# A change to a kernel

A Trainium2 kernel in raw Bass for eight cores. Each change is traced through the code before it is run; then its result is given, and at the end why.

## The inputs

From the reference program:

~~~python
D_MODEL = 1024
BATCH = 16
SEQ = 2048
DEPTH = 1
EPS = 1e-6
POOL_WINDOWS = (2, 4, 8, 16)
N_POOL_GROUPS = len(POOL_WINDOWS)
POOL_WIDTH = D_MODEL // 2
POOL_GC = POOL_WIDTH // N_POOL_GROUPS
HEAD_DIM = 64
N_Q_HEADS = (D_MODEL // 2) // HEAD_DIM
N_KV_HEADS = 2
GROUP = N_Q_HEADS // N_KV_HEADS
ATTN_WIDTH = N_Q_HEADS * HEAD_DIM
KV_WIDTH = N_KV_HEADS * HEAD_DIM
WINDOW = 128
BLOCK = 128
NEG_INF = -1e30
ROPE_THETA = 500000.0
ROT_DIM = HEAD_DIM // 4
N_BRANCHES = 2
GATE_WIDTH = N_BRANCHES * D_MODEL
IN_SPLITS = (POOL_WIDTH, POOL_WIDTH + ATTN_WIDTH, POOL_WIDTH + ATTN_WIDTH + KV_WIDTH,
             POOL_WIDTH + ATTN_WIDTH + 2 * KV_WIDTH)
IN_WIDTH = POOL_WIDTH + ATTN_WIDTH + 2 * KV_WIDTH + GATE_WIDTH
D_FF = 4 * D_MODEL
def setup_inputs(seed: int = 0) -> dict:
    key = jax.random.key(seed)
    ks = jax.random.split(key, 16)
    nrm = jax.random.normal
    f32 = jnp.float32
    def gain(k):
        return 1.0 + 0.1 * nrm(k, (DEPTH, D_MODEL), f32)
    return {
        "x": nrm(ks[0], (BATCH, SEQ, D_MODEL), f32),
        "g_mix_pre": gain(ks[1]),
        "w_in": nrm(ks[2], (DEPTH, D_MODEL, IN_WIDTH), f32) * D_MODEL ** -0.5,
        "b_in": 0.02 * nrm(ks[3], (DEPTH, IN_WIDTH), f32),
        "w_pool": nrm(ks[4], (DEPTH, N_POOL_GROUPS, POOL_GC, POOL_GC), f32) * POOL_GC ** -0.5,
        "pool_scale": 1.0 + 0.1 * nrm(ks[5], (DEPTH, POOL_WIDTH), f32),
        "attn_sinks": 0.5 * nrm(ks[6], (DEPTH, N_Q_HEADS), f32),
        "w_branch_pool": nrm(ks[7], (DEPTH, POOL_WIDTH, D_MODEL), f32) * POOL_WIDTH ** -0.5,
        "w_branch_attn": nrm(ks[8], (DEPTH, ATTN_WIDTH, D_MODEL), f32) * ATTN_WIDTH ** -0.5,
        "w_out": nrm(ks[9], (DEPTH, D_MODEL, D_MODEL), f32) * D_MODEL ** -0.5,
        "g_mix_post": gain(ks[10]),
        "g_mlp_pre": gain(ks[11]),
        "w_up": nrm(ks[12], (DEPTH, D_MODEL, D_FF), f32) * D_MODEL ** -0.5,
        "w_down": nrm(ks[13], (DEPTH, D_FF, D_MODEL), f32) * D_FF ** -0.5,
        "g_mlp_post": gain(ks[14]),
    }
~~~

## The kernel

This version passes the check below. Parts that the changes do not touch are left out, as marked.

~~~python
import contextlib
import numpy as np
import concourse.bass as bass
import concourse.mybir as mybir
from concourse.bass_utils import run_bass_kernel_spmd
F32 = mybir.dt.float32
BF16 = mybir.dt.bfloat16
I32 = mybir.dt.int32
AF = mybir.ActivationFunctionType
ALU = mybir.AluOpType
AX = mybir.AxisListType
NCORES = 8
D = 1024
SEQ = 2048
DFF = 4096
TOK_PER_CORE = 2 * SEQ
T = 512
NT = TOK_PER_CORE // T
LAST = NT - 1
EPS = 1e-6
ROPE_THETA = 500000.0
MAGIC = 12582912.0
FAR = 1e30
ENGINE_EVENTS = (
# ... lines 25 to 28 left out
class Events:
    def __init__(self, known):
        self.known = known
        self.seen = {}
        self.value = {}
        self.sem = {}
    def inc(self, sem, *key, by=1):
        self.value[sem] = self.value.get(sem, 0) + by
        self.seen[(sem,) + key] = (sem, self.value[sem])
        return self.sem[sem], by
    def same(self, sem, *key, as_):
        self.seen[(sem,) + key] = self.seen[as_]
    def ge(self, sem, *key):
        name, value = self.known[(sem,) + key] if self.known is not None else ("c_dve", 1)
        return self.sem[name], value
def build_once(known):
# ... lines 45 to 47 left out
    inc, same, ge = ev.inc, ev.same, ev.ge
    def din(name, shape):
        return nc.dram_tensor(name, shape, F32, kind="ExternalInput").ap()
# ... lines 51 to 66 left out
    y_d = nc.dram_tensor("y", [TOK_PER_CORE, D], F32, kind="ExternalOutput").ap()
    def scratch(name, shape, dt):
        return nc.dram_tensor(name, shape, dt, kind="Internal").ap()
# ... lines 70 to 76 left out
    def at(name, shape, dt, offset):
        n = 4 if dt in (F32, I32) else 2
        for d in shape[1:]:
            n *= d
        end[0] = max(end[0], offset + n)
        return nc.alloc_sbuf_tensor_at(name, shape, dt, offset=offset)
    place = [base]
    def sb(name, shape, dt):
        t = at(name, shape, dt, place[0])
        place[0] = (end[0] + 31) // 32 * 32
        return t
    zone_up = place[0]
    wqkv = sb("wqkv", [128, 8, 768], BF16)
    wu = sb("wu", [128, 8, 512], BF16)
    xin = sb("xin", [128, 2, 1024], F32)
# ... lines 92 to 100 left out
    ptp = sb("ptp", [128, 4, 128], BF16)
    vb = sb("vb", [128, 8, 128], BF16)
    place[0] = zone_up + 65536
    zone_mix = place[0]
    wmix = sb("wmix", [128, 8, 3072], BF16)
    wqkv_f = at("wqkv_f", [128, 8, 768], F32, zone_mix + 6144)
    wu_f = at("wu_f", [128, 8, 512], F32, zone_mix + 5 * 6144)
    zone_dn = zone_mix + 32768
# ... lines 109 to 123 left out
    zone_rl = place[0]
    bqkv = sb("bqkv", [128, 768], F32)
    cost = sb("cost", [128, 16, 8], F32)
    sint = sb("sint", [128, 16, 8], F32)
# ... lines 128 to 162 left out
    pa = es.enter_context(nc.psum_tensor("pa", [128, 1024], F32))
    pb = es.enter_context(nc.psum_tensor("pb", [128, 1024], F32))
    ps = es.enter_context(nc.psum_tensor("ps", [128, 2, 2, 256], F32))
    pt = es.enter_context(nc.psum_tensor("pt", [128, 512], F32))
    pv = es.enter_context(nc.psum_tensor("pv", [128, 512], F32))
    ps_bank = [ps[:, n, :, :].rearrange("p a b -> p (a b)") for n in range(2)]
    bank = [pa[:, 0:512], pa[:, 512:1024], pb[:, 0:512], pb[:, 512:1024], ps_bank[0], ps_bank[1], pt[:], pv[:]]
    def bank16(h):
        return bank[h].bitcast(BF16).rearrange("p (j n) -> p j n", j=8)
    pt16 = bank16(6)
    ps_alt = pa[:, :].rearrange("p (k g n) -> p k g n", k=2, g=2)
    tmpn = gt[:].rearrange("p a b n -> p a (b n)")
    diffs = (diff_even, diff_odd)
    wpoolf = gt[:, 0, 0, :].rearrange("p (g c) -> p g c", g=4)
    for name in ENGINE_EVENTS:
        ev.sem[name] = es.enter_context(nc.semaphore(name))
    dma_events = ["c_gpre", "c_qkv", "c_sink", "c_small", "c_gains", "w_qkv0", "w_qkv1", "w_u", "w_out", "gpost2"]
    dma_events += ["w_mix%d" % f for f in range(8)] + ["cast%d" % c for c in range(16)] + ["wl%d" % c for c in range(16)]
    dma_events += ["xl0", "xl1", "xl2", "xl3", "hst0", "hst1", "rl0", "rl1", "xs0", "xs1", "hs0", "hs1", "xb0", "xb1", "xb2", "ys0", "ys1", "ys2"]
    dma_events += ["ht%d" % n for n in range(12)] + ["h2t%d" % n for n in range(8)]
    for name in dma_events:
        ev.sem[name] = es.enter_context(nc.semaphore("d_" + name))
    PRE, POST, MLP, FF = range(4)
    def stat(kind, t, b, n):
        c = ((kind * 2 + t % 2) * 4 + b) * 4 + n
        return stats[:, c:c + 1]
    NM, SUM, REC = range(3)
    def small(hs, n):
        return att[:, hs % 2, n, :]
    def of_half(t8, h):
        return t8.rearrange("p (kv h g) -> p h kv g", kv=2, h=2)[:, h, :, :]
    def normed(a, hs):
        return ("pn_first" if a == 0 else "pn", a, hs)
    def block(a, hs):
        return (a % 4) * 4 + hs // 2
    def rows(n, b):
        r0 = n * T + b * 128
        return slice(r0, r0 + 128)
    def x_buffer(n, b):
        return xres[:, b % 2, :] if n < 2 and b >= 2 else xin[:, b % 2, :]
    def x_loaded(n, b):
        return "xl%d" % (b if n < 2 else b % 2)
    def score_bank(a, hs):
        return 0 if a == 0 and hs % 2 == 1 else 4
    def scores_of(a, hs):
        return ps_alt if score_bank(a, hs) == 0 else ps
    def score_part(a, hs, c0, c1):
        return scores_of(a, hs)[:, :, :, c0:c1].rearrange("p a b n -> p (a b) n")
    def key_columns(gb):
        return slice((15 - gb) * 128, (16 - gb) * 128)
    def h_bank(n, b):
        return (4, 5, 7, 6)[b] if n == 0 else 2
    def in_bank(n, c):
        return 2 + c % 2 if n == 0 else 4 + c % 2
    def wo_pair(t, b):
        return 0 if t < LAST - 1 or (b + LAST - t) % 2 == 0 else 2
    def sync_program(sp):
        def const(out, in_, sem, key=""):
            with nc.allow_non_contiguous_dma(reason="small constant load"):
                sp.dma_start(out=out, in_=in_).then_inc(*inc(sem, key, by=16))
        def load_x(n, b):
            if n == 1 or n == 2 and b < 2:
                sp.wait_ge(*ge("h", n - 1, b))
            elif n >= 2:
                sp.wait_ge(*ge("h", *divmod(n * 4 + b - 2, 4)))
            sp.dma_start(out=x_buffer(n, b), in_=x_d[rows(n, b), :]).then_inc(*inc(x_loaded(n, b), n, b, by=16))
        def norm_out(n, b):
            sp.wait_ge(*ge("h", n, b))
            sp.dma_start(out=h_d[rows(n, b), :], in_=htok[:, b % 2, :]).then_inc(*inc("hst%d" % (b % 2), n, b, by=16))
            if n * 4 + b + 2 < NT * 4:
                load_x(*divmod(n * 4 + b + 2, 4))
        def norm_back(n, b):
            sp.wait_ge(*ge("hst%d" % (b % 2), n, b))
            if n >= 3 and b == 0:
                sp.wait_ge(*ge("ga_mm", n - 3, 7))
            s = n % 3
            sp.dma_start_transpose(out=hT[:, s, :, b * 128:(b + 1) * 128], in_=h_d[rows(n, b), :]).then_inc(
                *inc("ht%d" % (s * 4 + b), n, b, by=16))
        def load_res(t, b):
            if t > 0 or b >= 2:
                before = divmod(t * 4 + b - 2, 4)
                sp.wait_ge(*ge("xs%d" % (b % 2), *before))
                sp.wait_ge(*ge("h2", *before))
            else:
                sp.wait_ge(*ge("h", 1, 2 + b))
            sp.dma_start(out=xres[:, b % 2, :], in_=x_d[rows(t, b), :]).then_inc(*inc("rl%d" % (b % 2), t, b, by=16))
        def store_x1(t, b):
            sp.wait_ge(*ge("x1", t, b))
            sp.dma_start(out=x1_d[rows(t, b), :], in_=xres[:, b % 2, :]).then_inc(*inc("xs%d" % (b % 2), t, b, by=16))
        def store_h2(t, b):
            sp.wait_ge(*ge("h2", t, b))
            sp.dma_start(out=h2_d[rows(t, b), :], in_=h2b[:, b % 2, :]).then_inc(*inc("hs%d" % (b % 2), t, b, by=16))
        def load_up(c):
            sp.wait_ge(*ge("cast%d" % c, 1))
            sp.dma_start(out=wup[:, 4 * c:4 * c + 4, :, :].rearrange("p j k n -> p j (k n)"),
                         in_=s_wup[4 * c:4 * c + 4].rearrange("j p n -> p j n")).then_inc(*inc("wl%d" % c, by=16))
        def load_dn(c):
            sp.wait_ge(*ge("cast%d" % (8 + c), 1))
            sp.dma_start(out=wdn[:, 4 * c:4 * c + 4, :],
                         in_=s_wdn[4 * c:4 * c + 4].rearrange("j p n -> p j n")).then_inc(*inc("wl%d" % (8 + c), by=16))
        def load_h2T(t):
            for b in range(4):
                sp.wait_ge(*ge("hs%d" % (b % 2), t, b))
                sp.dma_start_transpose(out=h2T[:, t % 2, :, b * 128:(b + 1) * 128], in_=h2_d[rows(t, b), :]).then_inc(
                    *inc("h2t%d" % ((t % 2) * 4 + b), t, by=16))
        load_x(0, 0)
        const(gpre[:], g_mix_pre.partition_broadcast(128), "c_gpre")
        for half in range(2):
            sp.dma_start(out=wqkv_f[:, half * 4:half * 4 + 4, :], in_=w_qkv[:, half * 4:half * 4 + 4, :]).then_inc(*inc("w_qkv%d" % half, by=16))
        load_x(0, 1)
        const(bqkv[:], b_qkv.partition_broadcast(128), "c_qkv")
        const(sink8[:], attn_sinks.partition_broadcast(128), "c_sink")
        load_x(0, 2)
        load_x(0, 3)
        sp.dma_start(out=wu_f[:], in_=w_u).then_inc(*inc("w_u", by=16))
        const(bug[:], b_ug, "c_small", "bug")
        const(pscale[:], pool_scale, "c_small", "pscale")
        const(wpoolf, w_pool, "c_small")
        for b in range(4):
            load_x(1, b)
        for b in range(2):
            load_x(2, b)
        for b in range(2):
            load_res(0, b)
        const(gpost[:], g_mix_post.partition_broadcast(128), "c_gains", "post")
        const(gpre2[:], g_mlp_pre.partition_broadcast(128), "c_gains")
        for t in range(-1, NT):
            if t == LAST:
                store_h2(t - 1, 1)
                load_res(t - 1, 3)
                store_x1(t - 1, 2)
            if t >= 1:
                store_x1(t - 1, 3)
                store_h2(t - 1, 2)
# ... lines 297 to 347 left out
        sp.dma_start(out=gpost2[:], in_=g_mlp_post.partition_broadcast(128)).then_inc(*inc("gpost2", by=16))
# ... lines 349 to 368 left out
            for b in range(4):
                n = t * 4 + b
                if t == LAST and b == 3:
                    for half in range(2):
                        cols = slice(half * 512, (half + 1) * 512)
                        sp.wait_ge(*ge("y_last", half))
                        sp.dma_start(out=y_d[rows(t, b), cols], in_=xb[:, n % 3, cols]).then_inc(*inc("ys%d" % (n % 3), n, by=16))
                    break
                sp.wait_ge(*ge("y", t, b))
                sp.dma_start(out=y_d[rows(t, b), :], in_=xb[:, n % 3, :]).then_inc(*inc("ys%d" % (n % 3), n, by=16))
                if n + 3 < NT * 4:
                    load_xb(*divmod(n + 3, 4))
        for n in range(NT * 4 - 3, NT * 4):
            sp.wait_ge(*ge("ys%d" % (n % 3), n))
    def tensor_program(pe):
        freed_by = {}
        def take(h, *released):
            if h in freed_by:
                pe.wait_ge(*ge(*freed_by[h]))
            freed_by[h] = released
        def qkv(n, b):
            take(2, "qkvp", n, b, 2)
            take(3, "qkvp", n, b, 2)
            pe.wait_ge(*(ge("hTc", n, b) if n < 2 else ge("ht%d" % (n % 3 * 4 + b), n, b)))
            for k in range(8):
                if n == 0 and b == 0 and k % 4 == 0:
                    pe.wait_ge(*ge("c_dve", "wqkv", k // 4))
                lhsT = hT[:, n % 3, k, b * 128:(b + 1) * 128]
                pe.matmul(pb[:, 0:512], lhsT=lhsT, rhs=wqkv[:, k, 0:512], start=k == 0, stop=k == 7)
                m = pe.matmul(pb[:, 512:768], lhsT=lhsT, rhs=wqkv[:, k, 512:768], start=k == 0, stop=k == 7)
            m.then_inc(*inc("qkv_mm", n, b))
        def h_transposes(n, b):
            h = h_bank(n, b)
            take(h, "hTc", n, b)
            pe.wait_ge(*ge("h", n, b))
            for k in range(8):
                m = pe.transpose(bank16(h)[:, k, :], htok[:, b % 2, k * 128:(k + 1) * 128], ident[:])
            m.then_inc(*inc("h_tr", n, b))
        def qk_transposes(n, b):
            take(6, "qkev", n, b, 1)
            pe.wait_ge(*ge("rope", n, b, 3))
            pe.wait_ge(*ge("qkvp", n, b, 2))
            for g in range(5):
                m = pe.transpose(pt16[:, g, :], qkb[:, b % 2, g * 128:(g + 1) * 128], ident[:])
            m.then_inc(*inc("qk_tr", n, b))
        def pool_in(n, c):
            take(in_bank(n, c), "u", n, c)
            if c == 0:
                for b in range(1, 4):
                    pe.wait_ge(*(ge("hTc", n, b) if n < 2 else ge("ht%d" % (n % 3 * 4 + b), n, b)))
                if n == 0:
                    pe.wait_ge(*ge("c_dve", "wu"))
            for k in range(8):
                m = pe.matmul(bank[in_bank(n, c)], lhsT=wu[:, k, c * 128:(c + 1) * 128], rhs=hT[:, n % 3, k, :], start=k == 0, stop=k == 7)
            m.then_inc(*inc("u_mm", n, c))
        def fuse(fo):
            take(0, "fused", fo)
            if fo == 0:
                pe.wait_ge(*ge("c_dve", "wpool"))
            for g in range(4):
                m = pe.matmul(bank[0][:, g * 128:(g + 1) * 128], lhsT=wpool[:, g, :],
                              rhs=wmix[:, fo, 2048 + g * 128:2048 + (g + 1) * 128], start=True, stop=True)
            m.then_inc(*inc("fuse_mm", fo))
        def scores(a, hs):
            tb, h = divmod(hs, 2)
            gb = block(a, hs)
            f = score_bank(a, hs)
            take(f, "ex", a, hs, 3)
            take(f + 1, "ex", a, hs, 3)
            s = scores_of(a, hs)
            pe.wait_ge(*ge("qkev", a, tb, 1))
            for g2 in range(2):
                for kv in range(2):
                    r0 = kv * 64
                    lhsT = qT[r0:r0 + 64, tb, 2 * h + g2, :]
                    if gb > 0:
                        m = pe.matmul(s[:, kv, g2, :], lhsT=lhsT, rhs=kT[r0:r0 + 64, (15 - gb) * 128:(17 - gb) * 128],
                                      start=True, stop=True, tile_position=(r0, 0))
                    else:
# ... lines 448 to 451 left out
        def prob_transposes(a, hs):
            take(6, "ptm", a, hs, 1)
            pe.wait_ge(*ge(*normed(a, hs)))
            for j in range(4):
                m = pe.transpose(pt16[:, j, :], pn[:, j, :], ident[:])
            m.then_inc(*inc("pt_mm", a, hs))
        def values(a, hs):
            h = hs % 2
            gb = block(a, hs)
            take(7, "yat", a, hs)
            pe.wait_ge(*ge("ptm", a, hs, 1))
            parts = ([(ptp, (gb - 1) % 8)] if gb > 0 else []) + [(ptc, gb % 8)]
            for n, (probs, ks) in enumerate(parts):
                for kv in range(2):
                    r0 = kv * 64
                    m = pe.matmul(pv[r0:r0 + 64, h * 256:(h + 1) * 256], lhsT=vb[:, ks, r0:r0 + 64],
                                  rhs=probs[:, 2 * kv:2 * kv + 2, :].rearrange("p j q -> p (j q)"),
                                  start=n == 0, stop=n == len(parts) - 1, tile_position=(0, r0))
                    if n == len(parts) - 1:
                        m.then_inc(*inc("pv_mm", a, hs) if kv == 1 else inc("pv_mm", a, hs, 0))
        def gate(t, fo, i):
            name = ("gp", "ga")[i]
            take(2 + i, name, t, fo)
            if t == 0 and i == (1 if fo < 2 else 0):
                pe.wait_ge(*ge("w_mix%d" % fo))
            for k in range(8):
                c0 = (k * 2 + i) * 128
                m = pe.matmul(bank[2 + i], lhsT=wmix[:, fo, c0:c0 + 128], rhs=hT[:, t % 3, k, :], start=k == 0, stop=k == 7)
            m.then_inc(*inc(name + "_mm", t, fo))
        def branch(t, fo, i):
            name = ("bp_mm", "ba_mm")[i]
            take(i, "t12", t, fo, i)
            if fo == 0 and i == 0:
                pe.wait_ge(*ge("diff", t, 3))
# ... lines 486 to 494 left out
        def mix_out(t, b):
            f = wo_pair(t, b)
            two = pa if f == 0 else pb
            take(f, "mixn", t, b)
            take(f + 1, "mixn", t, b)
            if t == 0 and b == 0:
                pe.wait_ge(*ge("w_out", 4))
            for k in range(8):
                if b == 0:
                    pe.wait_ge(*ge("merged", t, k))
                lhsT = merged[:, k, b * 128:(b + 1) * 128]
                pe.matmul(two[:, 0:512], lhsT=lhsT, rhs=wout[:, k, 0:512], start=k == 0, stop=k == 7)
                m = pe.matmul(two[:, 512:1024], lhsT=lhsT, rhs=wout[:, k, 512:1024], start=k == 0, stop=k == 7)
            m.then_inc(*inc("wo_mm", t, b))
        pe.wait_ge(*ge("c_dve", "ident"))
        h_transposes(0, 0)
        qkv(0, 0)
        h_transposes(0, 1)
        qkv(0, 1)
        qk_transposes(0, 0)
        scores(0, 0)
        h_transposes(0, 2)
        qk_transposes(0, 1)
        scores(0, 1)
        qkv(0, 2)
        h_transposes(0, 3)
        qkv(0, 3)
        qk_transposes(0, 2)
        prob_transposes(0, 0)
# ... lines 524 to 614 left out
    def scalar_program(sc):
        def pre_square(n, b):
            sc.wait_ge(*ge(x_loaded(n, b), n, b))
            if n > 0 or b >= 2:
                before = divmod(n * 4 + b - 2, 4)
                sc.wait_ge(*(ge("h_tr", *before) if before[0] < 2 else ge("hst%d" % (b % 2), *before)))
            sc.activation(out=htok[:, b % 2, :], in_=x_buffer(n, b), func=AF.Square, scale=1.0 / 32.0,
                          accum_out=stat(PRE, n, b, 0)).then_inc(*inc("presq", n, b))
        def copy_hT(n, b):
            sc.wait_ge(*ge("h_tr", n, b))
            sc.copy(out=hT[:, n, :, b * 128:(b + 1) * 128], in_=bank16(h_bank(n, b))).then_inc(*inc("hTc", n, b))
        def pool_in(n, c):
            sc.wait_ge(*ge("u_mm", n, c))
            if n > 0:
                sc.wait_ge(*ge("diff", n - 1, c))
                sc.wait_ge(*ge("halo", n - 1))
            sc.activation(out=up[:, c, 16:528], in_=bank[in_bank(n, c)], func=AF.Identity, bias=bug[:, c:c + 1]).then_inc(*inc("u", n, c))
        def qk_evict(n, b):
            gb = (n % 4) * 4 + b
            sc.wait_ge(*ge("qk_tr", n, b))
            if n > 0:
                sc.wait_ge(*ge("s_mm", n - 1, 2 * b + 1, 1))
            sc.activation(out=qT[:, b, :, :], in_=pt16[:, 0:4, :], func=AF.Copy, scale=-0.125).then_inc(*inc("qkev", n, b, 0))
            sc.copy(out=kT[:, key_columns(gb)], in_=pt16[:, 4, :]).then_inc(*inc("qkev", n, b, 1))
        def gate(t, fo, i):
            name = ("gp", "ga")[i]
            sc.wait_ge(*ge(name + "_mm", t, fo))
            if fo >= 2:
                sc.wait_ge(*ge("merged", t, fo - 2))
            elif t > 0:
                sc.wait_ge(*ge("x1", t - 1, 2 + fo))
            sc.activation(out=gt[:, fo % 2, i, :], in_=bank[2 + i], func=AF.Tanh, scale=0.5,
                          bias=bug[:, 4 + i * 8 + fo:5 + i * 8 + fo]).then_inc(*inc(name, t, fo))
        def exps(a, hs):
            sc.wait_ge(*ge("nm", a, hs))
            if a > 0 or hs > 0:
                sc.wait_ge(*ge(*normed(*divmod(a * 8 + hs - 1, 8))))
            for j in range(4):
                sc.activation(out=prob[:, j, 0:129], in_=score_part(a, hs, 0, 129)[:, j, :], func=AF.Exp, scale=-1.0,
                              bias=small(hs, NM)[:, j:j + 1], accum_out=small(hs, SUM)[:, j:j + 1]).then_inc(*inc("ex", a, hs, j))
        def prob_norm(a, hs):
            sc.wait_ge(*ge("rec", a, hs))
            sc.wait_ge(*ge("pt_mm", *divmod(a * 8 + hs - 1, 8)))
            for j in range(4):
                m = sc.activation(out=pn[:, j, :], in_=prob[:, j, 0:128], func=AF.Copy, scale=small(hs, REC)[:, j:j + 1])
            m.then_inc(*inc("pn", a, hs))
        def values(a, hs):
            tb, h = divmod(hs, 2)
            sc.wait_ge(*ge("pv_mm", a, hs))
            if a >= 2 and hs == 0:
                sc.wait_ge(*ge("ba_mm", a - 2, 7))
            sc.copy(out=yattn[:, a % 2, 2 * h:2 * h + 2, tb * 128:(tb + 1) * 128],
                    in_=pv[:, h * 256:(h + 1) * 256].rearrange("p (g q) -> p g q", g=2)).then_inc(*inc("yat", a, hs))
        def fuse(fo):
            sc.wait_ge(*ge("fuse_mm", fo))
            sc.copy(out=wmix[:, fo, 2048:2560], in_=bank[0]).then_inc(*inc("fused", fo))
        def post_square(t, b):
            sc.wait_ge(*ge("wo_mm", t, b))
            if b >= 2:
                sc.wait_ge(*ge("x1", t, b - 2))
            two = pa if wo_pair(t, b) == 0 else pb
            sc.activation(out=tmpn[:, b % 2, :], in_=two[:, :], func=AF.Square, scale=1.0 / 32.0,
                          accum_out=stat(POST, t, b, 0)).then_inc(*inc("postsq", t, b))
        def x1_square(t, b):
            sc.wait_ge(*ge("x1", t, b))
            if t > 0 or b >= 2:
                sc.wait_ge(*ge("hs%d" % (b % 2), *divmod(t * 4 + b - 2, 4)))
            sc.activation(out=h2b[:, b % 2, :], in_=xres[:, b % 2, :], func=AF.Square, scale=1.0 / 32.0,
                          accum_out=stat(MLP, t, b, 0)).then_inc(*inc("x1sq", t, b))
# ... lines 684 to 687 left out
        pre_square(0, 1)
        sc.wait_ge(*ge("c_dve", "ang"))
        sc.wait_ge(*ge("c_act", "first"))
        sc.activation(out=sint[:], in_=ang[:, 0, :, :], func=AF.Sin).then_inc(*inc("c_act", "sint"))
# ... lines 692 to 704 left out
        pre_square(1, 1)
        sc.wait_ge(*ge("c_dve", "consts"))
        for c in range(4):
            pool_in(0, c)
        qk_evict(0, 3)
        for t in range(-1, NT):
            a, n = t + 1, t + 2
            for fo in range(8):
# ... lines 713 to 731 left out
                if t == 0 and fo in SQUARES_2:
                    pre_square(2, SQUARES_2[fo])
                if t > 0 or t == 0 and fo >= 2:
                    gate(t, fo, 0)
                if t == 0:
                    fuse(fo)
                if 0 < a < NT and fo > 0:
                    exps(a, fo)
                if t > 0 or t == 0 and fo >= 2:
                    gate(t, fo, 1)
                if 0 < a < NT:
# ... lines 743 to 764 left out
        for t in range(NT):
# ... lines 766 to 776 left out
            for b in range(4):
# ... lines 778 to 784 left out
                sc.wait_ge(*ge("dn_mm", t, b))
                if t > 0 or b >= 2:
                    sc.wait_ge(*ge("y", *divmod(t * 4 + b - 2, 4)))
                else:
                    sc.wait_ge(*ge("x1", LAST, 2 + b))
                two = pa if b % 2 == 0 else pb
                sc.activation(out=tmp2[:, b % 2, :], in_=two[:, :], func=AF.Square, scale=1.0 / 32.0,
                              accum_out=stat(FF, t, b, 0)).then_inc(*inc("ffsq", t, b))
    def vector_program(ve):
        step = [0]
        def after(m):
            step[0] += 1
            m.then_inc(*inc("c_dve", step[0]))
            ve.wait_ge(*ge("c_dve", step[0]))
            return ("c_dve", step[0])
        def norm(n, b):
            ve.wait_ge(*ge("rs", PRE, n, b))
            if n == 0 and b == 0:
                ve.wait_ge(*ge("c_gpre", ""))
            ve.scalar_tensor_tensor(out=htok[:, b % 2, :], in0=x_buffer(n, b), scalar=stat(PRE, n, b, 2), in1=gpre[:],
                                    op0=ALU.mult, op1=ALU.mult).then_inc(*inc("h", n, b))
        def qkv(n, b):
            gb = (n % 4) * 4 + b
            ve.wait_ge(*ge("qkv_mm", n, b))
            if n == 0 and b == 0:
                ve.wait_ge(*ge("c_qkv", ""))
            if n >= 2:
                ve.wait_ge(*(ge("pv_mm", n - 2, 2 * b + 3) if b < 3 else ge("pv_mm", n - 1, 1)))
            ve.tensor_tensor(out=vb[:, gb % 8, :], in0=pb[:, 640:768], in1=bqkv[:, 640:768], op=ALU.add).then_inc(*inc("qkvp", n, b, 0))
            if n > 0 or b >= 2:
                before = divmod(n * 4 + b - 2, 4)
                ve.wait_ge(*ge("rope", *before, 3))
                ve.wait_ge(*ge("qk_tr", *before))
            heads = pb[:, 0:640].rearrange("p (h d) -> p h d", h=10)
            bias = bqkv[:, 0:640].rearrange("p (h d) -> p h d", h=10)
            ve.tensor_tensor(out=qkrot[:, b % 2, :, :], in0=heads[:, :, 0:16], in1=bias[:, :, 0:16],
                             op=ALU.add).then_inc(*inc("qkvp", n, b, 1))
            ve.tensor_tensor(out=qkb[:, b % 2, :].rearrange("p (h d) -> p h d", h=10)[:, :, 16:64], in0=heads[:, :, 16:64],
                             in1=bias[:, :, 16:64], op=ALU.add).then_inc(*inc("qkvp", n, b, 2))
        def score_max(a, hs):
            ve.wait_ge(*ge("s_mm", a, hs, 0))
            ve.wait_ge(*ge("s_mm", a, hs, 1))
            ve.tensor_scalar(out=scores_of(a, hs)[:, :, :, 128:129].rearrange("p a b n -> p a (b n)"), in0=of_half(sink8[:], hs % 2),
                             scalar1=-1.0, scalar2=None, op0=ALU.mult).then_inc(*inc("sk", a, hs))
            mask = maskp_i[:, 1:128].unsqueeze(1).broadcast_to([128, 4, 127])
            data = score_part(a, hs, 129, 256) if block(a, hs) > 0 else far[:].unsqueeze(1).broadcast_to([128, 4, 127])
            ve.copy_predicated(out=score_part(a, hs, 1, 128), mask=mask, data=data).then_inc(*inc("cp", a, hs))
            ve.wait_ge(*ge("cp", a, hs))
            ve.wait_ge(*ge("sk", a, hs))
            ve.tensor_reduce(out=small(hs, NM), in_=score_part(a, hs, 0, 129), axis=AX.X, op=ALU.min).then_inc(*inc("nm", a, hs))
        def prob_parts(a, hs):
            ve.wait_ge(*ge("pt_mm", a, hs))
            if a > 0 or hs > 0:
                ve.wait_ge(*ge("pv_mm", *divmod(a * 8 + hs - 1, 8)))
            ve.tensor_tensor(out=ptp[:], in0=pt16[:, 0:4, :], in1=maskp[:].unsqueeze(1).broadcast_to([128, 4, 128]),
                             op=ALU.mult).then_inc(*inc("ptm", a, hs, 0))
            ve.tensor_tensor(out=ptc[:], in0=pt16[:, 0:4, :], in1=maskc[:].unsqueeze(1).broadcast_to([128, 4, 128]),
                             op=ALU.mult).then_inc(*inc("ptm", a, hs, 1))
        def denominators(a, hs):
            ve.wait_ge(*ge("ex", a, hs, 3))
            ve.reciprocal(out=small(hs, REC), in_=small(hs, SUM)).then_inc(*inc("rec", a, hs))
        def merge(t, fo):
            for i, (gate, mm) in enumerate((("gp", "bp_mm"), ("ga", "ba_mm"))):
                ve.wait_ge(*ge(gate, t, fo))
                ve.wait_ge(*ge(mm, t, fo))
                g = gt[:, fo % 2, i, :]
                ve.scalar_tensor_tensor(out=g, in0=g, scalar=1.0, in1=bank[i], op0=ALU.add, op1=ALU.mult).then_inc(*inc("t12", t, fo, i))
        def post_gain(t, b):
            two = pa if wo_pair(t, b) == 0 else pb
            ve.wait_ge(*ge("postsq", t, b))
            if t == 0 and b == 0:
                ve.wait_ge(*ge("c_gains", ""))
            ve.tensor_tensor(out=tmpn[:, b % 2, :], in0=two[:, :], in1=gpost[:], op=ALU.mult).then_inc(*inc("mixn", t, b))
        def residual(t, b):
            ve.wait_ge(*ge("rs", POST, t, b))
            ve.wait_ge(*ge("mixn", t, b))
            ve.wait_ge(*ge("rl%d" % (b % 2), t, b))
            ve.scalar_tensor_tensor(out=xres[:, b % 2, :], in0=tmpn[:, b % 2, :], scalar=stat(POST, t, b, 2), in1=xres[:, b % 2, :],
                                    op0=ALU.mult, op1=ALU.add).then_inc(*inc("x1", t, b))
        def mlp_norm(t, b):
            ve.wait_ge(*ge("rs", MLP, t, b))
            ve.scalar_tensor_tensor(out=h2b[:, b % 2, :], in0=xres[:, b % 2, :], scalar=stat(MLP, t, b, 2), in1=gpre2[:],
                                    op0=ALU.mult, op1=ALU.mult).then_inc(*inc("h2", t, b))
        def last_block():
# ... lines 869 to 876 left out
            for half in range(2):
                cols = slice(half * 512, (half + 1) * 512)
                ve.wait_ge(*ge("ffn", LAST, 3, half))
                ve.scalar_tensor_tensor(out=xb[:, n % 3, cols], in0=tmp2[:, 1, cols], scalar=stat(FF, LAST, 3, 2), in1=xb[:, n % 3, cols],
                                        op0=ALU.mult, op1=ALU.add).then_inc(*inc("y_last", half))
        def pool_diff(a, gi):
            w = 2 ** (gi + 1)
# ... lines 884 to 889 left out
                                        op0=ALU.mult, op1=ALU.subtract)
            if a % 4 != 0:
                m.then_inc(*inc("diff", a, gi))
                return
            m.then_inc(*inc("win_d", a, gi, 0))
            ve.tensor_tensor(out=tmpc[:, 0:15], in0=cur[:, 16:31], in1=invc[:, gi, 0:15], op=ALU.mult).then_inc(*inc("win_d", a, gi, 1))
            ve.wait_ge(*ge("win_d", a, gi, 1))
            ve.tensor_tensor(out=diffT[:, gi, 0:15], in0=tmpc[:, 0:15], in1=up[:, gi, 16:31], op=ALU.subtract).then_inc(*inc("diff", a, gi))
            ve.wait_ge(*ge("diff", a, gi))
        after(ve.memset(far[:], FAR))
        ve.wait_ge(*ge("c_pool", "ident"))
        same("c_dve", "ident", as_=after(ve.tensor_copy(out=ident[:], in_=identf)))
        ve.wait_ge(*ge("c_pool", "pos"))
        after(ve.tensor_copy(out=posf, in_=posi))
        for n in range(8):
            inv_freq = float(np.float32(ROPE_THETA) ** np.float32(-(2.0 * n) / 16.0))
            after(ve.tensor_scalar(out=ang[:, 0, :, n], in0=posf, scalar1=inv_freq, scalar2=None, op0=ALU.mult))
        after(ve.tensor_scalar(out=ang[:, 1, :, :], in0=ang[:, 0, :, :], scalar1=float(np.pi / 2), scalar2=None, op0=ALU.add))
        c1 = 6.28125
        c2 = float(2.0 * np.pi - 6.28125)
        norm(0, 0)
        ve.wait_ge(*ge("w_qkv0"))
        same("c_dve", "wqkv", 0, as_=after(ve.tensor_copy(out=wqkv[:, 0:4, :], in_=wqkv_f[:, 0:4, :])))
        after(ve.tensor_scalar(out=angk, in0=ang, scalar1=float(1.0 / (2.0 * np.pi)), scalar2=MAGIC, op0=ALU.mult, op1=ALU.add))
        after(ve.tensor_scalar(out=angk, in0=angk, scalar1=-MAGIC, scalar2=None, op0=ALU.add))
        after(ve.scalar_tensor_tensor(out=ang, in0=angk, scalar=-c1, in1=ang, op0=ALU.mult, op1=ALU.add))
        after(ve.scalar_tensor_tensor(out=ang, in0=angk, scalar=-c2, in1=ang, op0=ALU.mult, op1=ALU.add))
        same("c_dve", "ang", as_=after(ve.tensor_scalar(out=ang, in0=ang, scalar1=3.1415925, scalar2=-3.1415925,
                                                        op0=ALU.min, op1=ALU.max)))
        ve.wait_ge(*ge("w_qkv1"))
        same("c_dve", "wqkv", 1, as_=after(ve.tensor_copy(out=wqkv[:, 4:8, :], in_=wqkv_f[:, 4:8, :])))
        ve.wait_ge(*ge("c_pool", "mask"))
        after(ve.tensor_copy(out=maskp_i[:], in_=maskf[:, 0, :]))
        after(ve.tensor_copy(out=maskp[:], in_=maskf[:, 1, :]))
        after(ve.tensor_scalar(out=maskc[:], in0=maskp[:], scalar1=-1.0, scalar2=1.0, op0=ALU.mult, op1=ALU.add))
        ve.wait_ge(*ge("c_act", "sint"))
        same("c_dve", "nsin", as_=after(ve.tensor_scalar(out=nsin[:], in0=sint[:], scalar1=-1.0, scalar2=None, op0=ALU.mult)))
        norm(0, 1)
        qkv(0, 0)
        norm(0, 2)
        qkv(0, 1)
        ve.wait_ge(*ge("c_sink", ""))
        score_max(0, 0)
        norm(0, 3)
        denominators(0, 0)
        qkv(0, 2)
        ve.wait_ge(*ge("c_pool", "inv"))
        for gi in range(4):
            after(ve.tensor_copy(out=invc[:, gi, :], in_=invi))
        for gi in range(4):
            after(ve.tensor_scalar(out=invc[:, gi, :], in0=invc[:, gi, :], scalar1=float(2 ** (gi + 1)), scalar2=None, op0=ALU.min))
        after(ve.reciprocal(out=invc[:], in_=invc[:]))
        ve.wait_ge(*ge("w_u"))
        same("c_dve", "wu", as_=after(ve.tensor_copy(out=wu[:], in_=wu_f[:])))
        ve.wait_ge(*ge("c_small", ""))
        same("c_dve", "wpool", as_=after(ve.tensor_tensor(out=wpool[:], in0=wpoolf, in1=pscale[:].unsqueeze(2).broadcast_to([128, 4, 128]),
                                                          op=ALU.mult)))
        same("c_dve", "consts", as_=after(ve.tensor_scalar(out=bug[:, 4:20], in0=bug[:, 4:20], scalar1=0.5, scalar2=None, op0=ALU.mult)))
        qkv(0, 3)
        score_max(0, 1)
        prob_parts(0, 0)
        norm(1, 0)
        denominators(0, 1)
        for t in range(-1, NT):
            a, n = t + 1, t + 2
            for fo in range(8):
                if t >= 0 and fo > 0:
                    merge(t, fo - 1)
                if a < NT and (t >= 0 or fo > 1):
                    score_max(a, fo)
                if fo == 0 and t > 0:
                    post_gain(t - 1, 3)
                if fo == 0 and t == LAST:
                    mlp_norm(t - 1, 1)
                    residual(t - 1, 2)
                if a < NT and fo > (1 if t < 0 else 0):
                    prob_parts(a, fo - 1)
                if t < 0 and fo in NORMS_1:
                    norm(*NORMS_1[fo])
                if t < 0 and fo > 1:
                    denominators(0, fo)
                if t < 0 and fo % 2 == 1:
                    qkv(1, fo // 2)
                if t < 0 and fo in FIRST_DIFF_AT:
                    pool_diff(a, FIRST_DIFF_AT[fo])
                if 0 < a < NT and fo > 0 and fo in DIFF_AT:
                    pool_diff(a, DIFF_AT[fo])
                if t == LAST and fo == 1:
                    residual(t - 1, 3)
                if fo == 2 and t > 0:
                    mlp_norm(t - 1, 2)
                if t == 0 and fo in NORMS_2:
                    norm(2, NORMS_2[fo])
                if fo == (5 if t < LAST else 4) and t > 0:
                    mlp_norm(t - 1, 3)
                if 0 < a < NT:
                    denominators(a, fo)
                if fo == 0 and 0 < t < LAST:
                    residual(t - 1, 3)
                if fo == 0 and 0 < a < NT:
                    pool_diff(a, DIFF_AT[fo])
            if t >= 0:
                merge(t, 7)
            for b in range(4):
                if 0 <= t < LAST - 1 and b > 1:
                    mlp_norm(t, b - 2)
                if 0 <= t < NT - 3 and b >= 1:
                    norm(t + 3, b - 1)
                if 0 <= t < LAST and b > 0:
                    post_gain(t, b - 1)
                if n < NT and t >= 0:
                    qkv(n, b)
                if a < NT and b == 0:
                    prob_parts(a, 7)
# ... lines 1004 to 1009 left out
                if 0 <= t < NT - 3 and b == 3:
                    norm(t + 3, 3)
        for t in range(NT):
            for j in range(32):
# ... lines 1014 to 1023 left out
            for b in range(4):
                two = pa if b % 2 == 0 else pb
                if t == LAST and b == 3:
                    last_block()
                    break
                ve.wait_ge(*ge("rs", FF, t, b))
                if t == 0 and b == 0:
                    ve.wait_ge(*ge("gpost2"))
                ve.scalar_tensor_tensor(out=tmp2[:, b % 2, :], in0=two[:, :], scalar=stat(FF, t, b, 2), in1=gpost2[:],
                                        op0=ALU.mult, op1=ALU.mult).then_inc(*inc("ffn", t, b))
    WIN_FIRST = (0, 1, 1, 0)
    WIN_LAST = (0, 0, 1, 1)
    WIN_AT = {0: ((0, 0),), 1: ((1, 0), (1, 1)), 2: ((2, 0), (2, 1)), 3: ((2, 2),), 4: ((3, 0), (3, 1)), 5: ((3, 2),), 6: ((3, 3),)}
    FIRST_GATES = {2: 0, 4: 1}
    SQUARES_1 = {1: (1, 2), 3: (1, 3)}
    NORMS_1 = {1: (1, 1), 2: (1, 2), 4: (1, 3)}
    DIFF_AT = {0: 0, 1: 1, 3: 2, 6: 3}
    FIRST_DIFF_AT = {1: 0, 2: 1, 4: 2, 7: 3}
    SQUARES_2 = {1: 0, 2: 1, 4: 2, 5: 3}
    NORMS_2 = {2: 0, 3: 1, 5: 2, 6: 3}
    def pool_program(po):
        def root(kind, t, b, sq, eps):
            po.wait_ge(*ge(sq, t, b))
            po.tensor_scalar(out=stat(kind, t, b, 1), in0=stat(kind, t, b, 0), scalar1=eps, scalar2=None,
                             op0=ALU.add).then_inc(*inc("rs", kind, t, b, "sum"))
            po.wait_ge(*ge("rs", kind, t, b, "sum"))
            po.tensor_tensor(out=stat(kind, t, b, 2), in0=stat(kind, t, b, 1), in1=mhalf[:], op=ALU.pow).then_inc(*inc("rs", kind, t, b))
        def rope(n, b):
            gb = (n % 4) * 4 + b
            q = b % 2
            rot, ra, rb = qkrot[:, q, :, :], ropea[:, q, :, :], ropeb[:, q, :, :]
            po.wait_ge(*ge("qkvp", n, b, 1))
            po.tensor_tensor(out=ra.rearrange("p h (two d) -> p (h two) d", two=2), in0=rot.rearrange("p h (two d) -> p (h two) d", two=2),
                             in1=cost[:, gb, :].unsqueeze(1).broadcast_to([128, 20, 8]), op=ALU.mult).then_inc(*inc("rope", n, b, 0))
            po.tensor_tensor(out=rb[:, :, 0:8], in0=rot[:, :, 8:16], in1=nsin[:, gb, :].unsqueeze(1).broadcast_to([128, 10, 8]),
                             op=ALU.mult).then_inc(*inc("rope", n, b, 1))
            po.tensor_tensor(out=rb[:, :, 8:16], in0=rot[:, :, 0:8], in1=sint[:, gb, :].unsqueeze(1).broadcast_to([128, 10, 8]),
                             op=ALU.mult).then_inc(*inc("rope", n, b, 2))
            po.wait_ge(*ge("rope", n, b, 2))
            if n > 0 or b >= 2:
                po.wait_ge(*ge("qk_tr", *divmod(n * 4 + b - 2, 4)))
            po.tensor_tensor(out=qkb[:, q, :].rearrange("p (h d) -> p h d", h=10)[:, :, 0:16], in0=ra, in1=rb,
                             op=ALU.add).then_inc(*inc("rope", n, b, 3))
        def window(a, gi, st):
            src = up[:, gi, :] if st == 0 else ptmp[:, (WIN_FIRST[gi] + st - 1) % 2, :]
# ... lines 1069 to 1079 left out
            if gi > 0 and st <= 1:
                po.wait_ge(*ge("diff", a, gi - 1))
            po.tensor_tensor(out=dst[:, lo:528], in0=src[:, lo:528], in1=src[:, lo - sh:528 - sh], op=ALU.add).then_inc(
                *inc("win", a, gi, st))
        def halo(a):
            for gi in range(4):
                po.wait_ge(*ge("diff", a, gi))
            if a % 4 != 3:
                po.tensor_copy(out=up[:, :, 0:16], in_=up[:, :, 512:528]).then_inc(*inc("halo", a))
            else:
                po.memset(up[:, :, 0:16], 0.0).then_inc(*inc("halo", a))
        def prob_norm(a, hs):
            po.wait_ge(*ge("rec", a, hs))
            if a > 0 or hs > 0:
                po.wait_ge(*ge("pt_mm", *divmod(a * 8 + hs - 1, 8)))
            po.tensor_tensor(out=pn[:], in0=prob[:, :, 0:128], in1=small(hs, REC).unsqueeze(2).broadcast_to([128, 4, 128]),
                             op=ALU.mult).then_inc(*inc("pn_first", a, hs))
        def merge(t, fo):
            po.wait_ge(*ge("t12", t, fo, 1))
            if t > 0 and fo == 0:
                po.wait_ge(*ge("wo_mm", t - 1, 3))
            po.tensor_tensor(out=merged[:, fo, :], in0=gt[:, fo % 2, 0, :], in1=gt[:, fo % 2, 1, :], op=ALU.add).then_inc(*inc("merged", t, fo))
        def cast_mix(f):
            if f in (1, 5):
                po.wait_ge(*ge("c_dve", *(("wqkv", 1) if f == 1 else ("wu",))))
            po.dma_start(out=wmix[:, f, :], in_=w_mix[f]).then_inc(*inc("w_mix%d" % f, by=16))
        def cast_mlp(c):
            src, dst = (w_up, s_wup) if c < 16 else (w_down, s_wdn)
            c0 = (c % 16) * 2
            po.dma_start(out=dst[c0:c0 + 2], in_=src[c0:c0 + 2]).then_inc(*inc("cast%d" % (c // 2), c % 2, by=16))
# ... lines 1110 to 1124 left out
        cast_mix(0)
        po.wait_ge(*ge("c_dve", "nsin"))
        po.wait_ge(*ge("c_act", "cost"))
        rope(0, 0)
# ... lines 1129 to 1188 left out
        for t in range(NT):
            for b in range(4):
                if t == LAST and b == 3:
                    po.wait_ge(*ge("ffsq", t, b, 0))
                    po.tensor_scalar(out=stat(FF, t, b, 1), in0=stat(FF, t, b, 0), scalar1=EPS, scalar2=None, op0=ALU.add).then_inc(
                        *inc("rs", FF, t, b, "first"))
                    po.wait_ge(*ge("rs", FF, t, b, "first"))
                    po.wait_ge(*ge("ffsq", t, b, 1))
                    po.tensor_tensor(out=stat(FF, t, b, 0), in0=stat(FF, t, b, 1), in1=stat(FF, t, b, 3), op=ALU.add).then_inc(
                        *inc("rs", FF, t, b, "sum"))
                    po.wait_ge(*ge("rs", FF, t, b, "sum"))
# ... lines 1200 to 1204 left out
                po.wait_ge(*ge("xb%d" % (n % 3), t, b))
                po.tensor_tensor(out=xb[:, n % 3, :], in0=xb[:, n % 3, :], in1=tmp2[:, b % 2, :], op=ALU.add).then_inc(*inc("y", t, b))
    sync_program(nc.sync)
    tensor_program(nc.tensor)
# ... lines 1209 to 1213 left out
def build_program():
    counts = build_once(None)[1]
    return build_once(counts)[0]
_CACHE = {}
# ... lines 1218 to 1222 left out
    def qkv_columns(w):
        r = w.shape[0]
        q = w[:, 512:1024].reshape(r, 2, 4, 64).transpose(0, 2, 1, 3).reshape(r, 512)
        return np.concatenate([q, w[:, 1024:1280]], axis=1)
# ... lines 1227 to 1257 left out
~~~

## The check

Each version is built for the chip and then run in the instruction-level simulator with its race detector on. The run must end, and the outputs must be finite and agree with the reference within bounds. A version can fail by a data race, a semaphore race, a deadlock, NaN or inf, wrong values, a read of memory that it has not written, or a refusal by the build. The simulator fills memory that was never written with NaN and refuses most reads of bytes that still belong to an earlier tile. The race detector takes semaphore waits and drains, with what follows from them, as order. Queue order serves between TensorE's matmuls and transposes, except in the row-tile case below; on another engine it does not order a compute instruction's write after an earlier compute instruction's read, whatever the distance. It also counts as data races, when nothing orders them, two engines on one PSUM bank and 32-partition quadrant, reads included; two matmuls from different row tiles of one tiling mode into one bank and quadrant; and two Pool instructions in which different Q7 cores both read or both write the same 16 partitions, the cores being counted from each operand's start partition. A wait on an engine's compute instruction covers its earlier compute instructions. Most reads of SBUF or PSUM bytes last written under another tensor's name are refused, padding included.

## Change 1, to the kernel above

~~~diff
--- before.py
+++ after.py
@@ -212,6 +212,8 @@
         return slice((15 - gb) * 128, (16 - gb) * 128)
     def h_bank(n, b):
         return (4, 5, 7, 6)[b] if n == 0 else 2
+    def qkv_pair(n, b):
+        return 0 if n == 0 and b % 2 else 2
     def in_bank(n, c):
         return 2 + c % 2 if n == 0 else 4 + c % 2
     def wo_pair(t, b):
@@ -270,8 +272,10 @@
         for half in range(2):
             sp.dma_start(out=wqkv_f[:, half * 4:half * 4 + 4, :], in_=w_qkv[:, half * 4:half * 4 + 4, :]).then_inc(*inc("w_qkv%d" % half, by=16))
         load_x(0, 1)
+        sp.wait_ge(*ge("w_qkv0"))
         const(bqkv[:], b_qkv.partition_broadcast(128), "c_qkv")
         const(sink8[:], attn_sinks.partition_broadcast(128), "c_sink")
+        sp.wait_ge(*ge("w_qkv1"))
         load_x(0, 2)
         load_x(0, 3)
         sp.dma_start(out=wu_f[:], in_=w_u).then_inc(*inc("w_u", by=16))
@@ -387,15 +391,17 @@
                 pe.wait_ge(*ge(*freed_by[h]))
             freed_by[h] = released
         def qkv(n, b):
-            take(2, "qkvp", n, b, 2)
-            take(3, "qkvp", n, b, 2)
+            f = qkv_pair(n, b)
+            two = pa if f == 0 else pb
+            take(f, "qkvp", n, b, 2)
+            take(f + 1, "qkvp", n, b, 2)
             pe.wait_ge(*(ge("hTc", n, b) if n < 2 else ge("ht%d" % (n % 3 * 4 + b), n, b)))
             for k in range(8):
                 if n == 0 and b == 0 and k % 4 == 0:
                     pe.wait_ge(*ge("c_dve", "wqkv", k // 4))
                 lhsT = hT[:, n % 3, k, b * 128:(b + 1) * 128]
-                pe.matmul(pb[:, 0:512], lhsT=lhsT, rhs=wqkv[:, k, 0:512], start=k == 0, stop=k == 7)
-                m = pe.matmul(pb[:, 512:768], lhsT=lhsT, rhs=wqkv[:, k, 512:768], start=k == 0, stop=k == 7)
+                pe.matmul(two[:, 0:512], lhsT=lhsT, rhs=wqkv[:, k, 0:512], start=k == 0, stop=k == 7)
+                m = pe.matmul(two[:, 512:768], lhsT=lhsT, rhs=wqkv[:, k, 512:768], start=k == 0, stop=k == 7)
             m.then_inc(*inc("qkv_mm", n, b))
         def h_transposes(n, b):
             h = h_bank(n, b)
@@ -805,17 +811,18 @@
                                     op0=ALU.mult, op1=ALU.mult).then_inc(*inc("h", n, b))
         def qkv(n, b):
             gb = (n % 4) * 4 + b
+            two = pa if qkv_pair(n, b) == 0 else pb
             ve.wait_ge(*ge("qkv_mm", n, b))
             if n == 0 and b == 0:
                 ve.wait_ge(*ge("c_qkv", ""))
             if n >= 2:
                 ve.wait_ge(*(ge("pv_mm", n - 2, 2 * b + 3) if b < 3 else ge("pv_mm", n - 1, 1)))
-            ve.tensor_tensor(out=vb[:, gb % 8, :], in0=pb[:, 640:768], in1=bqkv[:, 640:768], op=ALU.add).then_inc(*inc("qkvp", n, b, 0))
+            ve.tensor_tensor(out=vb[:, gb % 8, :], in0=two[:, 640:768], in1=bqkv[:, 640:768], op=ALU.add).then_inc(*inc("qkvp", n, b, 0))
             if n > 0 or b >= 2:
                 before = divmod(n * 4 + b - 2, 4)
                 ve.wait_ge(*ge("rope", *before, 3))
                 ve.wait_ge(*ge("qk_tr", *before))
-            heads = pb[:, 0:640].rearrange("p (h d) -> p h d", h=10)
+            heads = two[:, 0:640].rearrange("p (h d) -> p h d", h=10)
             bias = bqkv[:, 0:640].rearrange("p (h d) -> p h d", h=10)
             ve.tensor_tensor(out=qkrot[:, b % 2, :, :], in0=heads[:, :, 0:16], in1=bias[:, :, 0:16],
                              op=ALU.add).then_inc(*inc("qkvp", n, b, 1))
@@ -908,39 +915,39 @@
         c1 = 6.28125
         c2 = float(2.0 * np.pi - 6.28125)
         norm(0, 0)
-        ve.wait_ge(*ge("w_qkv0"))
-        same("c_dve", "wqkv", 0, as_=after(ve.tensor_copy(out=wqkv[:, 0:4, :], in_=wqkv_f[:, 0:4, :])))
         after(ve.tensor_scalar(out=angk, in0=ang, scalar1=float(1.0 / (2.0 * np.pi)), scalar2=MAGIC, op0=ALU.mult, op1=ALU.add))
         after(ve.tensor_scalar(out=angk, in0=angk, scalar1=-MAGIC, scalar2=None, op0=ALU.add))
         after(ve.scalar_tensor_tensor(out=ang, in0=angk, scalar=-c1, in1=ang, op0=ALU.mult, op1=ALU.add))
         after(ve.scalar_tensor_tensor(out=ang, in0=angk, scalar=-c2, in1=ang, op0=ALU.mult, op1=ALU.add))
         same("c_dve", "ang", as_=after(ve.tensor_scalar(out=ang, in0=ang, scalar1=3.1415925, scalar2=-3.1415925,
                                                         op0=ALU.min, op1=ALU.max)))
+        ve.wait_ge(*ge("w_qkv0"))
+        same("c_dve", "wqkv", 0, as_=after(ve.tensor_copy(out=wqkv[:, 0:4, :], in_=wqkv_f[:, 0:4, :])))
         ve.wait_ge(*ge("w_qkv1"))
         same("c_dve", "wqkv", 1, as_=after(ve.tensor_copy(out=wqkv[:, 4:8, :], in_=wqkv_f[:, 4:8, :])))
+        norm(0, 1)
         ve.wait_ge(*ge("c_pool", "mask"))
         after(ve.tensor_copy(out=maskp_i[:], in_=maskf[:, 0, :]))
         after(ve.tensor_copy(out=maskp[:], in_=maskf[:, 1, :]))
         after(ve.tensor_scalar(out=maskc[:], in0=maskp[:], scalar1=-1.0, scalar2=1.0, op0=ALU.mult, op1=ALU.add))
         ve.wait_ge(*ge("c_act", "sint"))
         same("c_dve", "nsin", as_=after(ve.tensor_scalar(out=nsin[:], in0=sint[:], scalar1=-1.0, scalar2=None, op0=ALU.mult)))
-        norm(0, 1)
         qkv(0, 0)
         norm(0, 2)
-        qkv(0, 1)
-        ve.wait_ge(*ge("c_sink", ""))
-        score_max(0, 0)
-        norm(0, 3)
-        denominators(0, 0)
-        qkv(0, 2)
         ve.wait_ge(*ge("c_pool", "inv"))
         for gi in range(4):
             after(ve.tensor_copy(out=invc[:, gi, :], in_=invi))
         for gi in range(4):
             after(ve.tensor_scalar(out=invc[:, gi, :], in0=invc[:, gi, :], scalar1=float(2 ** (gi + 1)), scalar2=None, op0=ALU.min))
         after(ve.reciprocal(out=invc[:], in_=invc[:]))
+        qkv(0, 1)
+        ve.wait_ge(*ge("c_sink", ""))
+        score_max(0, 0)
+        norm(0, 3)
+        denominators(0, 0)
         ve.wait_ge(*ge("w_u"))
         same("c_dve", "wu", as_=after(ve.tensor_copy(out=wu[:], in_=wu_f[:])))
+        qkv(0, 2)
         ve.wait_ge(*ge("c_small", ""))
         same("c_dve", "wpool", as_=after(ve.tensor_tensor(out=wpool[:], in0=wpoolf, in1=pscale[:].unsqueeze(2).broadcast_to([128, 4, 128]),
                                                           op=ALU.mult)))
@@ -955,7 +962,7 @@
             for fo in range(8):
                 if t >= 0 and fo > 0:
                     merge(t, fo - 1)
-                if a < NT and (t >= 0 or fo > 1):
+                if 0 < a < NT:
                     score_max(a, fo)
                 if fo == 0 and t > 0:
                     post_gain(t - 1, 3)
@@ -964,10 +971,12 @@
                     residual(t - 1, 2)
                 if a < NT and fo > (1 if t < 0 else 0):
                     prob_parts(a, fo - 1)
+                if t < 0 and fo > 1:
+                    denominators(0, fo)
+                if t < 0 and 0 < fo < 7:
+                    score_max(0, fo + 1)
                 if t < 0 and fo in NORMS_1:
                     norm(*NORMS_1[fo])
-                if t < 0 and fo > 1:
-                    denominators(0, fo)
                 if t < 0 and fo % 2 == 1:
                     qkv(1, fo // 2)
                 if t < 0 and fo in FIRST_DIFF_AT:
~~~

### Trace

1. The diff, in order.
- `qkv_pair(n, b)` is new: 0 for n = 0 with odd b, otherwise 2.
- Sync: `sp.wait_ge(*ge("w_qkv0"))` goes before the bqkv and sink8 loads, and `w_qkv1` before `load_x(0, 2)`.
- TensorE `qkv`: `take` and the matmul outputs use pa (banks 0, 1) or pb (banks 2, 3) by `qkv_pair`.
- Vector `qkv`: vb, qkrot and qkb are computed from the same `two`.
- Vector prologue: both wqkv casts go after the angle reduction, `norm(0, 1)` before the masks, the invc block before `qkv(0, 1)`, and the wu cast before `qkv(0, 2)`.
- Vector loop: at t = -1, `score_max(0, fo + 1)` is issued for fo 1 to 6, and `denominators` comes ahead of it.

2. Sync waits. `w_qkv0` and `w_qkv1` are each incremented once, by 16, by DMAs issued just above the waits. The first of these follows `load_x(0, 0)` and the gpre load, and `load_x` at n = 0 has no wait. Nothing they need sits below them on the sync queue, so no cycle starts here. The 16 is the full completion count, which the Trainium skill's DMA page gives as the point at which all data has landed. Later loads are only delayed.

3. Operands of `qkv`. pa and pb are both [128, 1024] F32, so `two[:, 0:512]` and `two[:, 512:768]` each stay in one bank. The two groups run in different banks, and each starts with `start=k == 0`. VectorE still has one PSUM input per instruction. The shapes are legal.

4. Do writer and reader agree on the pair? For n = 0 both programs give b = 0: pb, 1: pa, 2: pb, 3: pa; for n ≥ 1 both give pb. They agree.

5. Bank ownership on TensorE, by hand, from the printed calls:
- `h_transposes(0, 0)` takes bank 4.
- `qkv(0, 0)` takes 2, 3 and records qkvp(0,0,2).
- `h_transposes(0, 1)` takes 5.
- `qkv(0, 1)` takes 0, 1, which have no entry, and records qkvp(0,1,2).
- `qk_transposes(0, 0)` takes 6; `scores(0, 0)` takes 4, 5 after hTc(0,0) and hTc(0,1), and records ex(0,0,3).
- `h_transposes(0, 2)` takes 7; `qk_transposes(0, 1)` takes 6.
- `scores(0, 1)`: `score_bank(0, 1)` is 0, since `a == 0 and hs % 2 == 1`. It takes 0, 1 after qkvp(0,1,2), and `freed_by[0]` and `freed_by[1]` become ("ex", 0, 1, 3).
- `qkv(0, 2)` takes 2, 3 after qkvp(0,0,2).
- `h_transposes(0, 3)` takes 6.
- `qkv(0, 3)` takes 0, 1, so it first waits for ex(0,1,3).
In the old code `qkv(0, 3)` waited only on qkvp(0,2,2).

6. Can ex(0,1,3) arrive before `qkv(0, 3)` on TensorE? Its increment is the j = 3 trip of `exps(0, 1)`, the eighth on "ex" after four from `exps(0, 0)`. `exps` opens with `sc.wait_ge(*ge("nm", a, hs))`, so it needs nm(0,1), value 2. That increment exists only in the `tensor_reduce` that ends `score_max(0, 1)` on the vector queue.

7. Where does `score_max(0, 1)` stand on the vector queue? After the change the prologue runs `qkv(0, 1)`, `score_max(0, 0)`, `norm(0, 3)`, `denominators(0, 0)`, the wu cast, `qkv(0, 2)`, wpool, consts, and then the unchanged lines `qkv(0, 3)`, `score_max(0, 1)`, `prob_parts(0, 0)`. Could another call issue it earlier? The loop's new call gives heads 2 to 7 only, and the other is guarded by `0 < a < NT`, so no. Vector `qkv(0, 3)` opens with `ve.wait_ge(*ge("qkv_mm", n, b))`, value 4, incremented by the last matmul of TensorE's `qkv(0, 3)`.

8. The chain closes on itself. TensorE `qkv(0, 3)` waits for ex(0,1,3); the scalar engine's `exps(0, 1)` waits for nm(0,1); the vector engine reaches `score_max(0, 1)` only after its wait on qkv_mm(0,3); that count comes from TensorE `qkv(0, 3)`. Each engine's program carries its waits in order, and the Trainium skill's overview describes an own instruction stream and program counter per engine, synchronized only through semaphores. No later increment substitutes: nm, ex and qkv_mm are each raised only by their own kind, and the next ones lie behind the blocked instructions. This does not depend on timing.

9. Does the run get as far as that? Vector `qkv(0, 1)` needs qkv_mm(0,1), whose banks are free. `score_max(0, 0)` needs s_mm(0,0,·), whose inputs qkev(0,0,1) and the hTc releases precede. `norm(0, 3)` lets h_tr(0,3) proceed. `qkv(0, 2)` on TensorE needs hTc(0,2) and qkvp(0,0,2), both earlier. Nothing shown stops the run sooner; parts of the scalar and Pool order are left out.

10. Remaining places. The wqkv casts now come after "ang", and the `same` keys move with their `after` calls, so TensorE still waits for the right casts. `norm(0, 1)` still needs its rs count, whose `pre_square(0, 1)` stands ahead of the scalar engine's wait on "ang". The invc block keeps its `c_pool` "inv" wait ahead of the copies, and the wu cast keeps its `w_u` wait. The overlays behind invi and angk are in left-out lines, so their new order cannot be judged.

11. In the loop at t = -1, fo = 1, `score_max(0, 2)` waits on s_mm(0,2,0) and s_mm(0,2,1), and `denominators(0, 2)` follows at fo = 2, after it, as ex requires. The TensorE side of these trips is left out, but it lies beyond the stop in step 8.

12. Weighing. The operands, the bank agreement and the casts give no fault. The cycle over banks 0 and 1 among TensorE, scalar and vector is certain on every schedule and falls in the prologue, before any output is stored. The forecast is that the run stops with instructions waiting on each other: TensorE at `qkv(0, 3)`, vector at its qkv_mm wait, scalar at nm(0,1).

Verdict before the run: it deadlocks (chance of passing: 3 in 100).

### Result

The version deadlocked.

~~~text
DeadlockException: Deadlock detected!
simulate(): machine quiescent with 5 timeline(s) still parked — deadlock:
  Core 0: PE waits for ACT, ACT waits for PE.
  Core 0: PE is stuck at I-869 (EventSemaphore, just before kernel.py:403): ex (Sem121) is 4 and must be >= 8. ACT I-10477 (Activation, kernel.py:659) would add 1, but comes 5 instructions after I-10472, where ACT is stuck; 251 more instructions would add to it.
  Core 0: ACT is stuck at I-10472 (EventSemaphore, just before kernel.py:643): qk_tr (Sem109) is 2 and must be >= 3. PE I-895 (Matmult, kernel.py:418) would add 1, but comes 26 instructions after I-869, where PE is stuck; 29 more instructions would add to it.
  Core 0: PL is stuck at I-15897 (EventSemaphore, just before kernel.py:1065): qkvp (Sem131) is 9 and must be >= 11. DVE I-13195 (TensorTensor, kernel.py:820) would add 1, but comes 1 instruction after I-13194, where DVE is stuck; 86 more instructions would add to it.
  Core 0: DVE is stuck at I-13194 (EventSemaphore, just before kernel.py:820): qkv_mm (Sem100) is 3 and must be >= 4. PE I-887 (Matmult, kernel.py:404) would add 1, but comes 18 instructions after I-869, where PE is stuck; 28 more instructions would add to it.
  Core 0: SP is stuck at I-124 (EventSemaphore, just before kernel.py:230): h (Sem130) is 4 and must be >= 5. DVE I-13211 (TensorScalarPtr, kernel.py:810) would add 1, but comes 17 instructions after I-13194, where DVE is stuck; 27 more instructions would add to it.
~~~

## Trying a fix

Steps 5 to 8 found this: PE at kernel.py:403 needs ex 8 (has 4), DVE needs qkv_mm 4 (has 3). ACT parks earlier, at qk_tr 3, behind PE's `qkv(0, 3)`. Reordering vector alone therefore fails; `qkv_pair` must return b = 3 to pb, keeping b = 1 on pa.

~~~diff
--- before.py
+++ after.py
@@ -214,5 +214,5 @@
         return (4, 5, 7, 6)[b] if n == 0 else 2
     def qkv_pair(n, b):
-        return 0 if n == 0 and b % 2 else 2
+        return 0 if n == 0 and b == 1 else 2
     def in_bank(n, c):
         return 2 + c % 2 if n == 0 else 4 + c % 2
~~~

TensorE's `qkv(0, 3)` now waits only for qkvp(0,2,2), which vector raises before its wait on qkv_mm 4, so the ring opens. Both programs read the same `qkv_pair`, and pa keeps `qkv(0, 1)`. The risk is a second fault in the loop at t = -1: `score_max(0, fo + 1)` now precedes `norm` and `qkv(1, fo // 2)`, and the TensorE order there is left out. A pass is likelier. Chance of passing: 82 in 100.

The patched version passed the check.

The run confirms that the patched version ends, with its results within bounds; it was not run on a chip. The patch cures the fault: at `qkv(0, 3)` it replaces the wait for ex(0,1,3) by the one for qkvp(0,2,2), which stood there before change 1. It gives up pa for `qkv(0, 3)`, which again shares pb with `qkv(0, 2)`; `qkv(0, 1)` keeps pa. No other printed place needs mending. In the forecast, "now waits only for qkvp(0,2,2)" is false: TensorE's `qkv(0, 3)` also waits for hTc(0,3).

## Why change 1 failed

The deciding rule is in the code: `take` adds the wait for a bank's last user to TensorE's program, and each engine's waits stand in program order, so a release that lies behind the waiting matmul on any path never comes. Before the change, `qkv` always used banks 2 and 3, which the printed `scores` never takes. A chip would hang too (not run); the Trainium skill's hang page lists unsatisfiable semaphore waits as a cause.

The trace in hindsight. The forecast before the run was right. Steps 5 to 8 decided it. The loop through the vector engine in step 8 is real in the code, but the message reports a nearer one, between TensorE and the scalar engine.

False: step 12, "scalar at nm(0,1)": it is parked at qk_tr, ahead of `exps(0, 1)`. False: step 5, "waited only on qkvp(0,2,2)": the old `qkv(0, 3)` also waited on hTc(0,3).

Part of the scalar order was left out, as step 9 says, and the result confirms that the run gets that far. The overlay doubt of step 10 and the loop order of step 11 are not settled by the failure; the patched version passed the check with the same vector order.

To carry over. When a matmul group moves to PSUM banks that another user takes in between, follow the bank's release through every engine and check that no increment it needs lies behind the matmul that waits.
